# A change to a kernel

A Trainium2 kernel in Tile. Each change is traced through the code before it is run; then its result is given, and at the end why.

## The inputs

From the reference program:

~~~python
D_MODEL = 1024
BATCH = 1
SEQ = 256
DEPTH = 2
MEM_LEN = 256
CHUNK = 64
Q_BLOCK = 128
ROPE_THETA = 10000.0
EPS = 1e-6
NEG_BIG = -1e30
DIFF_HEADS = 8
DIFF_HD = 64
DIFF_VD = 2 * DIFF_HD
DIFF_W = DIFF_HEADS * DIFF_VD
LRU_W = D_MODEL
LRU_BLOCKS = 8
LRU_BW = LRU_W // LRU_BLOCKS
CONV_W = 4
RG_C = 8.0
XATTN_HEADS = 4
XATTN_HD = D_MODEL // XATTN_HEADS
XATTN_W = XATTN_HEADS * XATTN_HD
N_BRANCH = 3
D_FF = 4 * D_MODEL
IN_SPLITS = (
    2 * DIFF_HEADS * DIFF_HD,
    2 * DIFF_HEADS * DIFF_HD,
    DIFF_W,
    LRU_W,
    LRU_W,
    XATTN_W,
    N_BRANCH * D_MODEL,
)
N_IN = sum(IN_SPLITS)
DEPTH_2 = 1
HEAD_DIM = 64
N_SB = 4
N_MOBA = 4
N_FOX = 4
N_DSA = 4
BRANCH_W = 4 * HEAD_DIM
N_BRANCH_2 = 4
MOBA_BLOCK = 256
MOBA_TOPK = 3
MOBA_Q_CHUNK = 32
DSA_TOPK = 256
IDX_HEADS = 8
IDX_DIM = 32
T5_BUCKETS = 32
T5_MAX_DIST = 128
D_FF_2 = 2816
CONV_W_2 = 3
RMS_EPS = 1e-6
NEG_BIG_2 = -1e30
P_IN = int(sum(IN_SIZES))
_drawn_inputs = setup_inputs
def setup_inputs(seed=0):
    out = dict(first_inputs(seed))
    for name, value in second_inputs(seed + 1).items():
        if name != "x":
            out[name + "_2"] = value
    return out
def setup_inputs(seed=0):
    import zlib
    import numpy as np
    out = dict(_drawn_inputs(seed))
    spreads = {}
    factors = {'norm_mem': 5.793,
     'rg_ba': 5.621,
     'rg_bi': 2.695,
     'norm_mix_g_2': 6.228,
     'norm_ffn_g_2': 7.435,
     'norm_final_g_2': 8.051,
     'fox_b_f_2': 8.0,
     'conv_b_2': 28.933}
    for name, (base, spread) in spreads.items():
        noise = np.random.default_rng([zlib.crc32(name.encode()), seed]).standard_normal(out[name].shape)
        drawn = base * np.exp(spread * noise) if base else spread * noise
        out[name] = __import__('jax').numpy.asarray(drawn.astype(out[name].dtype))
    for name, factor in factors.items():
        out[name] = (out[name] * factor).astype(out[name].dtype)
    return out
~~~

## The kernel

This version passes the check below. Parts that the changes do not touch are left out, as marked.

~~~python
import math
import numpy as np
import concourse.bass as bass
import concourse.tile as tile
from concourse import mybir
F = mybir.dt.float32
FR = mybir.dt.float32r
BF = mybir.dt.bfloat16
AF = mybir.ActivationFunctionType
OP = mybir.AluOpType
AX = mybir.AxisListType
D = 1024
# ... lines 13 to 41 left out
NPAR = _param_layout()
# ... lines 43 to 76 left out
def arrays(**inp):
    g = {k: np.asarray(v) for k, v in inp.items()}
    a = {}
    par = np.zeros((128, NPAR), np.float32)
# ... lines 81 to 83 left out
    for l in range(DEPTH):
# ... lines 85 to 88 left out
        put("nme", l, _feat(g["norm_mem"][l]))
# ... lines 90 to 112 left out
    put("nm2", 0, _feat(g["norm_mix_g_2"][0]))
    put("nf2", 0, _feat(g["norm_ffn_g_2"][0]))
# ... lines 115 to 117 left out
    a["par"] = par
# ... lines 119 to 135 left out
    a["up2"] = np.ascontiguousarray(
# ... lines 137 to 145 left out
    a["memT"] = np.ascontiguousarray(g["mem"][0].T.reshape(8, 128, S).transpose(1, 0, 2))
    a.update(constants())
    return a
def plan():
# ... lines 150 to 174 left out
    out += [("up2", j) for j in range(NT2)]
# ... lines 176 to 178 left out
class Prog:
    AHEAD = 2
    STAGE = 3
    SEGS = 3
    GAP = 2
    def __init__(self, tc, A, out, pools, dbg=None):
        self.tc, self.nc, self.A, self.out, self.dbg = tc, tc.nc, A, out, dbg
        self.cp, self.wp, self.sp, self.kp, self.pp, self.dp = pools
        self.plan = plan()
        self.pos = self.dpos = self.spos = 0
        self.staged, self.split = {}, {}
        self.pend, self.light, self.heavy = [], [], []
# ... lines 191 to 216 stand in the diff
            e = n // 4 if self.spos < 4 else n
# ... lines 218 to 223 stand in the diff
        assert self.plan[self.pos] == (key, j), (self.plan[self.pos], key, j)
        r = self.split.pop(self.pos)
        self.pos += 1
        return r
    def run_light(self):
        for g in list(self.light):
            if next(g, "end") == "end":
                self.light.remove(g)
    def spawn(self, g, prio=5, gap=None):
        self.heavy.append([prio, self.clock, g, gap or self.GAP])
        self.heavy.sort(key=lambda h: h[0])
# ... lines 235 to 248 left out
            e()
    def step(self, mm, ev=None, early=False):
        if early:
            self.pump()
        self.flush()
        self.run_light()
        self.run_heavy()
# ... lines 256 to 268 stand in the diff
        def g():
            while key not in ok:
                yield
            fn()
        self.light.append(g())
    def later(self, fn, n=1):
        def g():
            for _ in range(n):
                yield
            fn()
        self.light.append(g())
# ... lines 280 to 282 left out
        mm(out, lhsT=l[0], rhs=r[1], start=False, stop=False, skip_group_check=True)
        mm(out, lhsT=l[1], rhs=r[0], start=False, stop=stop, skip_group_check=True)
    def mm_w(self, bank, w, X, nk=8, p0=0, first=True, last=True, kstride=256, c0=0):
        for k in range(nk):
            p, i = divmod(k, 2)
            r = (X[0][p0 + p][:, i, :], X[1][p0 + p][:, i, :])
            for t in range(2):
# ... lines 290 to 295 stand in the diff
            r = (w[0][:, k * cols:(k + 1) * cols], w[1][:, k * cols:(k + 1) * cols])
            for t in range(2):
# ... lines 298 to 303 stand in the diff
        if scale is None:
            nc.scalar.activation(hi, src, AF.Copy)
            nc.vector.tensor_sub(lo, src, hi.bitcast(F))
        else:
            nc.scalar.activation(hi, src, AF.Copy, scale=scale)
            nc.vector.scalar_tensor_tensor(lo, src, scale, hi.bitcast(F), op0=OP.mult, op1=OP.subtract)
        return hi, lo
    def hilo_g(self, src, gcols):
        nc = self.nc
        hi, lo = self.t(FR, name="hi"), self.t(FR, name="lo")
        for i in range(2):
            nc.scalar.activation(hi[:, i, :], src[:, i, :], AF.Copy, scale=gcols[i])
        for i in range(2):
            nc.vector.scalar_tensor_tensor(lo[:, i, :], src[:, i, :], gcols[i], hi[:, i, :].bitcast(F),
                                           op0=OP.mult, op1=OP.subtract)
        return hi, lo
    def square(self, src):
        sq = self.t(name="sq")
        self.nc.scalar.activation(sq, src, AF.Square)
        return sq
    def par(self, nm, l, j):
        o, _ = PCOLS[nm, l]
        return self.P[:, o + j:o + j + 1]
    def sumsq(self, bank, sq, first, last):
        n = sq.shape[1]
        for i in range(n):
            for t in range(2):
                self.nc.tensor.matmul(bank[:, t:t + 1], lhsT=sq[:, i, t * 128:(t + 1) * 128], rhs=self.ones,
                                      start=first and i == 0 and t == 0, stop=last and i == n - 1,
                                      skip_group_check=True)
    def fold(self, a, b=None):
        if b is None:
# ... lines 336 to 338 left out
    def rstd(self, out, src, n, inv):
        v = self.small(n, name="v")
        self.nc.vector.tensor_scalar(v, src, inv, EPS, op0=OP.mult, op1=OP.add)
        self.nc.gpsimd.tensor_tensor(out, v, self.mhalf[:, :n], op=OP.pow)
    def spread(self, bank, rs, R):
        for t in range(2):
            self.nc.tensor.transpose(bank[:, 256 + t * 128:256 + (t + 1) * 128],
                                     rs[:, t:t + 1].to_broadcast([128, 128]), self.ident)
        self.nc.scalar.activation(R, bank[:, 256:], AF.Copy)
    def normtiles(self, name):
        rs = self.cp.tile([128, 2], F, tag="rs", bufs=4, name="rs" + name)
        R = self.cp.tile([128, 256], F, tag="R", bufs=4, name="R" + name)
        return rs, R
    def dump(self, name, t, rows=128):
        if self.dbg is not None and name in self.dbg:
# ... lines 354 to 359 stand in the diff
        cst = cp.tile([128, 960], F, name="cst")
        lamv = self.t(name="lamv").rearrange("p a b -> p (a b)")
        def load_mem(ps):
            for p in ps:
                nc.sync.dma_start(out=self.mem[p], in_=A["memT"][:, 2 * p:2 * p + 2, :])
        def load_x():
            nc.sync.dma_start(out=lamv, in_=bass.AP(tensor=A["lamv"].tensor, offset=A["lamv"].offset,
# ... lines 367 to 375 stand in the diff
        self.anti = cst[:, 128:256]
        self.rope = cst[:, 256:512].rearrange("p (t c) -> p t c", t=2)
        self.causal_f = cst[:, 512:640]
        self.ones = cp.tile([128, 1], F, name="ones")
        nc.vector.memset(self.ones, 1.0)
        self.mhalf = cp.tile([128, 16], F, name="mhalf")
        nc.vector.memset(self.mhalf, -0.5)
# ... lines 383 to 387 left out
        self.zeros = cp.tile([128, 256], F, name="zeros")
        nc.gpsimd.memset(self.zeros, 0.0)
    def setup2(self):
# ... lines 391 to 395 left out
        self.neglam = cp.tile([128, 2], F, name="neglam")
        self.sublng = cp.tile([128, 2], F, name="sublng")
        pr = self.t(name="pr").rearrange("p a b -> p (a b)")
        lv = lamv.rearrange("p (l j a) -> p l j a", l=2, j=4)
        dot = self.small(4)
        for l in range(2):
            for j in range(2):
                nc.vector.tensor_mul(pr[:, :64], lv[:, l, 2 * j, :], lv[:, l, 2 * j + 1, :])
                nc.vector.tensor_reduce(dot[:, 2 * l + j:2 * l + j + 1], pr[:, :64], axis=AX.X, op=OP.add)
        ex = self.small(4)
        nc.scalar.activation(ex, dot, AF.Exp)
        for l in range(2):
# ... lines 408 to 410 left out
            nc.vector.tensor_scalar(self.sublng[:, l:l + 1], self.par("sub", l, 0), 1.0 - li, None, op0=OP.mult)
        self.hb = cp.tile([128, 2, 40], F, name="hb")
        self.sp2 = cp.tile([128, 2, 8], F, name="sp2")
        self.sp4 = cp.tile([128, 2, 8], F, name="sp4")
        for l in range(2):
            o, _ = PCOLS["bg", l]
            nc.vector.tensor_scalar(self.hb[:, l, 0:24], self.P[:, o:o + 24], 0.5, None, op0=OP.mult)
            o, _ = PCOLS["rba", l]
            nc.vector.tensor_scalar(self.hb[:, l, 24:40], self.P[:, o:o + 16], 0.5, None, op0=OP.mult)
            o, _ = PCOLS["rla", l]
            lam = self.P[:, o:o + 8]
            sp = self.small(8)
# ... lines 423 to 435 left out
    def softplus_neg(self, out, lam, n):
        nc = self.nc
        a, e, w, z = (self.small(n) for _ in range(4))
        nc.scalar.activation(a, lam, AF.Abs)
        nc.scalar.activation(e, a, AF.Exp, scale=-1.0)
        self.log1p_exp(out, e, w, z)
# ... lines 442 to 452 stand in the diff
            bank = self.ps()
            def mm(j=j, bank=bank):
                self.mm_w(bank, self.take(f"kvk{l}", j), M)
            def ev(j=j, bank=bank):
                K[j] = self.t(name="Km")
                self.nc.vector.tensor_mul(K[j], bank.rearrange("p (a b) -> p a b", a=2),
                                          self.Rm[:, None, :].to_broadcast([128, 2, 256]))
            yield mm, lambda ev=ev: self.when(self.mok, "R", ev)
    def kvv(self, l, M, V):
        for c in range(2):
            banks = [self.ps(), self.ps()]
            for half in range(2):
                def mm(c=c, half=half, banks=banks):
                    self.mm_x(banks, self.take(f"kvv{l}", 2 * c + half), M, half)
                def ev(c=c, banks=banks):
                    for t in range(2):
                        V[c, t] = self.t(name="Vm", shape=(128, 512))
                        self.nc.scalar.activation(V[c, t], banks[t], AF.Copy, scale=self.rsm[:, t:t + 1])
                yield mm, ((lambda ev=ev: self.when(self.mok, "rs", ev)) if half else None)
    def rope_ev(self, bank, t, rs, dst):
        nc = self.nc
        z = bank.rearrange("p (g h c) -> p g h c", g=8, h=2)
        cosb = self.rope[:, t, None, 0:64].to_broadcast([128, 8, 64])
        o = self.t(name="rz", shape=(128, 512))
        ov = o.rearrange("p (g h c) -> p g h c", g=8, h=2)
        r = rs[:, t:t + 1]
        m = self.t(name="rm", shape=(128, 512))
# ... lines 480 to 482 left out
        for h in range(2):
            sb = self.rope[:, t, None, 64 + 32 * h:96 + 32 * h].to_broadcast([128, 8, 32])
            nc.vector.scalar_tensor_tensor(mv[:, :, h, :], z[:, :, 1 - h, :], r, sb, op0=OP.mult, op1=OP.mult)
        nc.vector.tensor_add(o, o, m)
        def tr():
            pt = self.ps()
            for j in range(4):
                nc.tensor.transpose(pt[:, j * 128:(j + 1) * 128], o[:, j * 128:(j + 1) * 128], self.ident)
            for j in range(2):
                nc.scalar.activation(dst[j][:, :, t * 128:(t + 1) * 128],
                                     pt[:, j * 256:(j + 1) * 256].rearrange("p (a b) -> p a b", a=2), AF.Copy)
        self.later(tr, 2)
    def attn_pair(self, l, p, Q, K, V, Y):
# ... lines 496 to 498 left out
        mx, nb, ls, r = (self.sp.tile([128, 8], F, tag="at", bufs=24, name="at") for _ in range(4))
        ee, PT = {}, {}
        yb = [None]
        def scores(h):
            c0 = 4 * h
            for c in range(2):
                s = self.ps()
# ... lines 506 to 512 left out
                e = self.t(name="e", shape=(128, 512))
                for t in range(2):
                    o, n = 128 * t, 128 * (t + 1)
                    j = c0 + 2 * c + t
                    nc.vector.tensor_reduce(mx[:, j:j + 1], s[:, o:o + n], axis=AX.X, op=OP.max)
# ... lines 518 to 536 left out
        def transp(h):
            a = ee[h, 0]
            pt = self.ps()
            for j in range(3):
                nc.tensor.transpose(pt[:, j * 128:(j + 1) * 128], a[:, j * 128:(j + 1) * 128], self.ident)
            PT[h] = self.t(name="PT", shape=(128, 512))
            nc.scalar.activation(PT[h][:, :384], pt[:, :384], AF.Copy)
        def pv(h):
            if h == 0:
                yb[0] = self.ps()
# ... lines 547 to 566 left out
        sq = self.t(name="ysq", shape=(128, 512))
# ... lines 568 to 579 left out
    def mem_head(self, h, q, K, V, Y):
# ... lines 581 to 598 left out
        pt = self.ps()
# ... lines 600 to 604 left out
        nc.scalar.activation(PT, pt.rearrange("p (a b) -> p a b", a=2), AF.Copy)
        yield
        o = self.ps()
# ... lines 608 to 612 left out
        Y[h] = self.hilo(o.rearrange("p (a b) -> p a b", a=2))
    def lru_ev(self, l, p, bank, st):
# ... lines 615 to 617 left out
        for i in range(2):
            n = 2 * p + i
            nc.scalar.activation(xc[:, i, :], z[:, i, :], AF.Identity, scale=self.par("cw", l, 24 + n),
                                 bias=self.par("cb", l, n))
        for j in range(1, 4):
            for i in range(2):
                n = 2 * p + i
                nc.vector.scalar_tensor_tensor(xc[:, i, j:], z[:, i, :256 - j], self.par("cw", l, (3 - j) * 8 + n),
# ... lines 626 to 628 left out
    def lru_gates(self, l, p, st):
        nc = self.nc
        xc = st["xc", p]
        br, bi = self.ps(), self.ps()
# ... lines 633 to 639 left out
        for i in range(2):
            n = 2 * p + i
            c = slice(i * 256, (i + 1) * 256)
            nc.scalar.activation(ti[:, i, :], bi[:, c], AF.Tanh, scale=0.5, bias=self.hb[:, l, 32 + n:33 + n])
            nc.scalar.activation(s[:, i, :], br[:, c], AF.Tanh, scale=0.5, bias=self.hb[:, l, 24 + n:25 + n])
            nc.scalar.activation(a0[:, i, :], s[:, i, :], AF.Exp, scale=self.sp4[:, l, n:n + 1],
                                 bias=self.sp4[:, l, n:n + 1])
            nc.scalar.activation(s[:, i, :], s[:, i, :], AF.Tanh, scale=self.sp2[:, l, n:n + 1],
# ... lines 648 to 660 left out
    def lru_root(self, l, st):
# ... lines 662 to 664 left out
        for p in range(4):
# ... lines 666 to 671 left out
            st["Y"][p] = self.hilo(u)
    def gelu_ev(self, p, bank, st):
# ... lines 674 to 680 left out
        nc.scalar.activation(w, w, AF.Tanh, scale=math.sqrt(2.0 / math.pi))
        nc.vector.scalar_tensor_tensor(w, w, 1.0, z, op0=OP.add, op1=OP.mult)
        st["gy", p] = w
    def wstep(self, key, j, X, ev, early=False, **kw):
        bank = self.ps()
        self.step(lambda: self.mm_w(bank, self.take(key, j), X, **kw), (lambda: ev(bank)) if ev else None, early)
    def wpair(self, key, j, X, ev, early=False):
        banks = [self.ps(), self.ps()]
        def mm():
            w = [self.take(key, j), self.take(key, j + 1)]
            for p in range(4):
                for bank, ww in zip(banks, w):
                    for i in range(2):
                        k = 2 * p + i
                        r = (X[0][p][:, i, :], X[1][p][:, i, :])
                        for t in range(2):
# ... lines 697 to 702 stand in the diff
        self.step(mm, evs, early)
    def post_chunk(self, j, bank, post, box):
        b = bank.rearrange("p (a b) -> p a b", a=2)
        sq = self.square(b)
        if j < 3:
            y = box["y", j] = self.t(name="yg")
            for i in range(2):
                self.nc.scalar.activation(y[:, i, :], b[:, i, :], AF.Copy, scale=self.par(*post, 2 * j + i))
        else:
            box["y", j] = b
        self.sum_chunk(j, sq, box)
    def sum_chunk(self, j, sq, box):
        if j == 0:
            box["sq"] = sq
        elif j < 3:
            self.fold(box["sq"], sq)
            if j == 2:
                self.fold(box["sq"])
        else:
            def acc():
                bank = box["bank"] = self.ps()
                self.sumsq(bank, box["sq"][:, 0:1, :], True, False)
                self.sumsq(bank, sq, False, True)
                rs = self.cp.tile([128, 2], F, tag="rs", bufs=4, name="rsp")
                v = self.small(2, name="v")
                self.nc.vector.tensor_scalar(v, bank[:, :2], 1.0 / D, None, op0=OP.mult)
                if "q2" in box:
                    self.nc.vector.tensor_mul(v, v, box["q4"])
                self.nc.vector.tensor_scalar(v, v, EPS, None, op0=OP.add)
                self.nc.gpsimd.tensor_tensor(rs, v, self.mhalf[:, :2], op=OP.pow)
# ... lines 733 to 739 stand in the diff
        return R
    def post_norm(self, box, post, pre, nxt):
        nc = self.nc
        while "rs" not in box:
            yield
        R = self.spread_box(box)
        def grow(p, r):
            y, x, hi = box["y", p], self.X[p], nxt["hi"][p]
            if p < 3:
                t, c = y, slice(*r)
                nc.vector.tensor_mul(t[:, c, :], y[:, c, :],
                                     R[:, None, :].to_broadcast([128, r[1] - r[0], 256]))
            else:
                t, c = self.t(name="yt"), slice(*r)
                for i in range(*r):
                    nc.vector.scalar_tensor_tensor(t[:, i, :], y[:, i, :], self.par(*post, 2 * p + i), R,
                                                   op0=OP.mult, op1=OP.mult)
            nc.vector.tensor_add(x[:, c, :], x[:, c, :], t[:, c, :])
            for i in range(*r):
                nc.scalar.activation(hi[:, i, :], x[:, i, :], AF.Copy, scale=self.par(*pre, 2 * p + i))
        def low(p, r):
            for i in range(*r):
                nc.vector.scalar_tensor_tensor(nxt["lo"][p][:, i, :], self.X[p][:, i, :], self.par(*pre, 2 * p + i),
                                               nxt["hi"][p][:, i, :].bitcast(F), op0=OP.mult, op1=OP.subtract)
        for p in range(4):
            nxt["hi"].append(self.t(FR, name="hi"))
            nxt["lo"].append(self.t(FR, name="lo"))
        todo = [(0, (0, 1)), (0, (1, 2)), (1, (0, 2)), (2, (0, 2)), (3, (0, 2))]
        for n, (p, r) in enumerate(todo):
            grow(p, r)
            if n:
# ... lines 771 to 777 stand in the diff
            box.extend(sqs())
            for p in range(1, 4):
                self.fold(box[0], box[p])
            self.fold(box[0])
        self.tails.append(squares)
        yield
        yield
        bank = self.ps()
        def tail():
            self.sumsq(bank, box[0][:, 0:1, :], True, True)
            self.rstd(rs, bank[:, :2], 2, 1.0 / D)
            ok["rs"] = True
        self.tails.append(tail)
        yield
        if R is None:
            return
        def tail2():
            self.spread(bank, rs, R)
            ok["R"] = True
# ... lines 797 to 813 stand in the diff
        HH = ([], [])
        ok = {}
        self.light.append(self.norm_x(X["sq"], rs, R, ("nmp", l, HH), ok))
        XX = (X["hi"], X["lo"])
        Q, K, V = {}, {}, {}
        YA, YM, YL = {}, {}, {}
        st = {"n": 0, "Y": YL}
        for g in range(2):
            for hf in range(2):
                st["w", g, hf] = self.t(name="rgw", shape=(128, 512))
                nc.sync.dma_start(out=st["w", g, hf], in_=self.A[f"rgw{l}"][:, g, hf * 512:(hf + 1) * 512])
        for c in range(2):
            for w in range(3):
                banks = [self.ps(), self.ps()]
                for half in range(2):
                    def mm(c=c, w=w, half=half, banks=banks):
                        self.mm_x(banks, self.take(f"inq{l}", (2 * w + c) * 2 + half), XX, half)
                    def ev(c=c, w=w, banks=banks):
                        if w < 2:
                            dst = [self.t(name="qk"), self.t(name="qk")]
                            (Q, K)[w][2 * c], (Q, K)[w][2 * c + 1] = dst
                            for t in range(2):
                                self.rope_ev(banks[t], t, rs, dst)
                        else:
                            for t in range(2):
                                V[c, t] = self.t(name="V", shape=(128, 512))
                                nc.scalar.activation(V[c, t], banks[t], AF.Copy, scale=rs[:, t:t + 1])
                            for p in (2 * c, 2 * c + 1):
                                self.spawn(self.attn_pair(l, p, Q, K, V, YA), 4)
                    self.step(mm, (lambda ev=ev: self.when(ok, "rs", ev)) if half else None)
        XX = HH
        def qm_ev(j):
            def ev(bank):
                q = self.t(name="qm")
                nc.scalar.activation(q, bank.rearrange("p (a b) -> p a b", a=2), AF.Copy)
                self.spawn(self.mem_head(j, q, KM, VM, YM), 3)
            return ev
        for j in range(4):
            self.wstep(f"inw{l}", 8 + j, XX, qm_ev(j))
        for j in range(4):
            self.wstep(f"inw{l}", j, XX, lambda bank, j=j: self.lru_ev(l, j, bank, st))
        for j in range(4):
            self.wstep(f"inw{l}", 4 + j, XX, lambda bank, j=j: self.light.append(self.gelu_ev(j, bank, st)))
        if l == 1:
            self.spawn(self.t5_tables(), 9)
        acc, MH, ML = {}, {}, {}
        for b, key, Y in ((2, "pm", YM), (1, "pl", YL), (0, "pa", YA)):
            tg = {}
            def gate_ev(j, tg=tg, b=b):
                def ev(bank):
                    gz = self.t(name="gz")
                    for i in range(2):
                        n = 8 * b + 2 * j + i
                        nc.scalar.activation(gz[:, i, :], bank[:, i * 256:(i + 1) * 256], AF.Tanh, scale=0.5,
# ... lines 868 to 870 left out
            def merge_ev(j, tg=tg, b=b):
                def ev(bank):
                    bv = bank.rearrange("p (a b) -> p a b", a=2)
                    nc.vector.scalar_tensor_tensor(tg[j], tg[j], 1.0, bv, op0=OP.add, op1=OP.mult)
                    if b == 2:
                        acc[j] = tg[j]
                    else:
                        nc.vector.tensor_add(acc[j], acc[j], tg[j])
                    if b == 0:
                        MH[j], ML[j] = self.hilo(acc[j], scale=0.5)
                return ev
            for j in range(4):
                self.wstep(f"inw{l}", 12 + 4 * b + j, XX, gate_ev(j))
            self.need(Y)
            YY = ([Y[p][0] for p in range(4)], [Y[p][1] for p in range(4)])
            for j in range(4):
                self.wstep(f"{key}{l}", j, YY, merge_ev(j))
# ... lines 888 to 892 left out
        self.wpair(f"wo{l}", 0, MM, wo_ev)
        for j in range(2, 4):
            self.wstep(f"wo{l}", j, MM, wo_ev(j), True)
        nxt = {"hi": [], "lo": []}
        self.light.append(self.post_norm(box, ("nmo", l), ("nlp", l), nxt))
# ... lines 898 to 903 left out
        XX = (nxt["hi"], nxt["lo"])
        rs2 = self.cp.tile([128, 2], F, tag="rs", bufs=4, name="rs2")
        self.light.append(self.norm_x(nxt["sq"], rs2))
        AH, AL = {}, {}
        def up_ev(j):
            def ev(bank):
# ... lines 910 to 913 left out
                AH[j], AL[j] = self.hilo(rl)
            return ev
        self.wpair(f"up{l}", 0, XX, up_ev)
# ... lines 917 to 946 left out
    def t5_tables(self):
# ... lines 948 to 956 left out
        ps = self.ps()
# ... lines 958 to 962 left out
        for p in range(4):
# ... lines 964 to 968 left out
            ps = self.ps()
# ... lines 970 to 1016 left out
    def attn_out(self, st, h, PT, v):
# ... lines 1018 to 1021 left out
        if st["n"] == 4:
            st["Y"].append(self.hilo(st["o"].rearrange("p (a b) -> p a b", a=2)))
    def sb_head(self, h, Q, K, V, st):
        nc = self.nc
        s = self.ps()
        self.qk_scores(s, Q, K, h)
        self.diag(s, self.strictb)
        th, pr, E = (self.t(name="sb", shape=(128, 512)) for _ in range(3))
        nc.scalar.activation(th[:, :384], s[:, :384], AF.Tanh, scale=0.0625)
# ... lines 1031 to 1041 left out
    def fox_head(self, h, Q, K, V, c, st):
        nc = self.nc
        s = self.ps()
# ... lines 1045 to 1049 left out
        e = self.t(name="fe", shape=(128, 512))
# ... lines 1051 to 1057 left out
    def t5_head(self, h, Q, K, V, g0, add, st):
        nc = self.nc
        s = self.ps()
        if add is None:
# ... lines 1062 to 1068 left out
        e = self.t(name="te", shape=(128, 512))
# ... lines 1070 to 1078 left out
    def dsa_index(self, xq, xk, w, box):
        nc = self.nc
        acc = self.t(name="isc", shape=(128, 512))
        nc.gpsimd.memset(acc[:, 128:256], 0.0)
        nc.vector.tensor_copy(acc[:, 0:128], self.causal_f)
        nc.vector.tensor_copy(acc[:, 256:384], self.causal_f)
        for h in range(8):
            s = self.ps()
# ... lines 1087 to 1091 left out
            rl = self.t(name="rl2", shape=(128, 512))
            nc.scalar.activation(rl[:, :384], s[:, :384], AF.Relu)
            for t, o, n in self.SEG:
                nc.vector.scalar_tensor_tensor(acc[:, o:o + n], rl[:, o:o + n], w[t][:, h:h + 1], acc[:, o:o + n],
# ... lines 1096 to 1098 left out
        m8 = [self.sp.tile([128, 8], F, tag="at", bufs=24, name="m8") for _ in range(2)]
        for rnd in range(8):
            for t, o, n in self.SEG:
                nc.vector.max(out=m8[t], in_=acc[:, o:o + n])
            for t, o, n in self.SEG:
                nc.vector.match_replace(out=acc[:, o:o + n], in_to_replace=m8[t], in_values=acc[:, o:o + n],
# ... lines 1105 to 1107 left out
        add = self.t(BF, name="add", shape=(128, 512))
        nc.vector.tensor_scalar(add[:, :384], acc[:, :384], REPL, NEG, op0=OP.not_equal, op1=OP.mult)
        box["add"] = add
    def fox_cum(self, ff, c):
        nc = self.nc
        ps = self.ps()
        for t in range(2):
            nc.tensor.transpose(ps[0:4, t * 128:(t + 1) * 128], ff[t], self.ident)
        f, a, e, w, z = (self.t(name="fx", shape=(128, 512))[0:4, 0:256] for _ in range(5))
        nc.vector.tensor_scalar(f, ps[0:4, 0:256], self.foxb[0:4, 0:1], None, op0=OP.add)
        nc.scalar.activation(a, f, AF.Abs)
        nc.scalar.activation(e, a, AF.Exp, scale=-1.0)
        yield
        self.log1p_exp(a, e, w, z)
        yield
        nc.vector.scalar_tensor_tensor(a, f, 0.0, a, op0=OP.min, op1=OP.subtract)
        nc.vector.tensor_tensor_scan(c[0:4, :], a, self.zeros[0:4, :], 0.0, op0=OP.add, op1=OP.add)
    def block2(self, X):
        nc = self.nc
# ... lines 1127 to 1133 stand in the diff
        nc.sync.dma_start(out=sel, in_=self.A["cst2"][:, 768:1280])
        self.sel = sel
        self.foxb = self.cp.tile([4, 1], F, name="foxb")
        nc.sync.dma_start(out=self.foxb, in_=self.A["foxb"])
        FT, box = {}, {}
        YB = {i: [] for i in range(4)}
        BR = {i: {"Y": YB[i]} for i in range(4)}
        names = ["ixq", "kk", "dsq", "mbq", "mbk", "fxq", "fxk", "sbq", "sbk"]
        def f_ev(j):
            def ev(bank):
# ... lines 1144 to 1146 left out
                else:
                    nc.scalar.activation(o, bank.rearrange("p (a b) -> p a b", a=2), AF.Copy)
# ... lines 1149 to 1165 left out
        def tok(key, V, cols):
            banks = [self.ps(), self.ps()]
            for half in range(2):
                def ev():
                    for t in range(2):
                        V[t] = self.t(name="V2", shape=(128, 512))
                        nc.scalar.activation(V[t][:, :cols], banks[t][:, :cols], AF.Copy, scale=rs[:, t:t + 1])
                    if key == "in2b":
                        box["c"] = self.t(name="cum", shape=(128, 512))[:, 0:256]
                        self.spawn(self.fox_cum([VB[t][:, 320:324] for t in range(2)], box["c"]), 1)
                self.step(lambda: self.mm_x(banks, self.take(key, half), XX, half, cols),
                          (lambda: self.when(ok, "rs", ev)) if half else None)
        tok("in2b", VB, 332)
        for j in range(3):
            self.wstep("in2f", j, XX, lambda bank, j=j: self.when(ok, "R", lambda: f_ev(j)(bank)))
        tok("in2a", VA, 512)
        XX = HN
        for j in range(3, 9):
            self.wstep("in2f", j, XX, f_ev(j))
        tg = {}
        def gate_ev(i, j):
            def ev(bank):
                gz = self.t(name="g2")
                nc.scalar.activation(gz, bank.rearrange("p (a b) -> p a b", a=2), AF.Tanh, scale=0.5)
# ... lines 1190 to 1192 left out
        for i in (1, 2, 0, 3):
            for j in range(4):
# ... lines 1195 to 1200 left out
                self.wstep("g2", 4 * i + j, XX, gate_ev(i, j))
        assert ds_started
        acc, MH, ML = {}, {}, {}
        for n, i in enumerate((1, 2, 0, 3)):
            self.need(YB[i], 1)
            yh, yl = YB[i][0]
            banks = [self.ps() for _ in range(4)]
            def mm(i=i, banks=banks):
                w = self.take("br", i)
                for j in range(4):
                    self.mm_w(banks[j], w, ([yh], [yl]), nk=2, kstride=1024, c0=256 * j)
            def ev(i=i, n=n, banks=banks):
                for j in range(4):
# ... lines 1214 to 1216 left out
                    if n == 0:
                        acc[j] = g
                    else:
                        nc.vector.tensor_add(acc[j], acc[j], g)
                    if n == 3:
                        MH[j], ML[j] = self.hilo(acc[j], scale=0.5)
# ... lines 1223 to 1225 left out
        bk = {}
        GH, GL, HH, HL = [], [], [], []
        def add_x(j, bank, split):
            nc.vector.tensor_add(self.X[j], self.X[j], bank.rearrange("p (a b) -> p a b", a=2))
            self.sum_chunk(j, self.square(self.X[j]), bk)
            if split:
                hi, lo = self.hilo_g(self.X[j], [self.par("nf2", 0, 2 * j + i) for i in range(2)])
                GH.append(hi)
                GL.append(lo)
        self.wpair("wo2", 0, MM, lambda j: lambda bank: add_x(j, bank, True))
        for j in range(2, 4):
# ... lines 1237 to 1265 stand in the diff
                for i in range(2):
                    n = i * NT2 + j
                    nc.scalar.activation(a[:, i, :], b[:, i, :], AF.Identity, scale=self.par("cw2", 0, 88 + n),
                                         bias=self.par("cb2", 0, n))
                for d in (1, 2):
                    for i in range(2):
                        n = i * NT2 + j
                        nc.vector.scalar_tensor_tensor(a[:, i, d:], b[:, i, :256 - d],
                                                       self.par("cw2", 0, 44 * (2 - d) + n), a[:, i, d:],
                                                       op0=OP.mult, op1=OP.add)
                self.light.append(ffn_rest(j, a))
        def ffn_rest(j, a):
            yield
            p, i = divmod(j, 2)
            if i == 0:
                AH[p], AL[p] = self.t(FR, name="ah"), self.t(FR, name="al")
                pair[p] = self.t(name="vv")
            v = pair[p]
            nc.scalar.activation(a[:, 0, :], a[:, 0, :], AF.Gelu)
            nc.vector.tensor_mul(v[:, i, :], a[:, 0, :], a[:, 1, :])
            if i:
# ... lines 1287 to 1295 stand in the diff
        for c in range(4):
            bank = self.ps()
            for kc in range(3):
                key, idx, nk = (("dn2a", 2 * c + kc, 8), ("dn2b", c, 6))[kc == 2]
                self.step(lambda: self.mm_w(bank, self.take(key, idx), XX, nk=nk, p0=4 * kc, first=kc == 0,
                                            last=kc == 2),
                          (lambda bank=bank, c=c: add_x(c, bank, False)) if kc == 2 else None)
        self.settle()
        R = self.spread_box(bk)
        for p in range(4):
            for i in range(2):
                nc.vector.scalar_tensor_tensor(self.X[p][:, i, :], self.X[p][:, i, :], self.par("nfin", 0, 2 * p + i),
                                               R, op0=OP.mult, op1=OP.mult)
            nc.sync.dma_start(out=self.out[:, 2 * p:2 * p + 2, :], in_=self.X[p])
    def run(self):
        nc = self.nc
        self.setup()
        M = self.mem_split(0)
        self.rsm, self.Rm = (self.cp.tile([128, n], F, name=f"rm{n}") for n in (2, 256))
        self.mok = {}
        self.light.append(self.norm_x(lambda: [self.square(self.mem[p]) for p in range(4)], self.rsm, self.Rm,
# ... lines 1317 to 1323 stand in the diff
                X["hi"].append(hi)
                X["lo"].append(lo)
        self.later(prep, 4)
        for mm, ev in self.kvv(0, M, V0):
            self.step(mm, ev)
        for mm, ev in self.kvk(0, M, K0):
            self.step(mm, ev)
        X, K1, V1 = self.layer(0, X, K0, V0, ("nmp", 1))
        X, _, _ = self.layer(1, X, K1, V1, ("nm2", 0))
        self.block2(X)
def program(tc, A, out, dbg=None):
    with tc.tile_pool(name="cp", bufs=1) as cp, tc.tile_pool(name="wp", bufs=1) as wp, \
            tc.tile_pool(name="sp", bufs=12) as sp, tc.tile_pool(name="kp", bufs=58) as kp, \
            tc.tile_pool(name="pp", bufs=8, space=bass.MemoryType.PSUM) as pp, \
            tc.tile_pool(name="dp", bufs=1, space=bass.MemoryType.DRAM) as dp, tc.manual_schedule():
        Prog(tc, A, out, (cp, wp, sp, kp, pp, dp), dbg).run()
def kernel(**inputs):
# ... lines 1341 to 1343 left out
    feed, A = {}, {}
    for name, a in arrays(**inputs).items():
        a = np.ascontiguousarray(a)
        feed[f"in_{name}_dram"] = a
        A[name] = nc.dram_tensor(f"in_{name}_dram", a.shape, mybir.dt.from_np(a.dtype), kind="ExternalInput").ap()
    out = nc.dram_tensor("out_0_dram", (128, 8, S), F, kind="ExternalOutput").ap()
    with tile.TileContext(nc) as tc:
        program(tc, A, out)
# ... lines 1352 to 1354 left out
~~~

## The check

Each version is built for the chip and then run in the instruction-level simulator with its race detector on. The run must end, and the outputs must be finite and agree with the reference within bounds. A version can fail by a data race, a semaphore race, a deadlock, NaN or inf, wrong values, a read of memory that it has not written, or a refusal by the build. The simulator fills memory that was never written with NaN and refuses most reads of bytes that still belong to an earlier tile. Tile gives a tile its slot at its first write; tiles of one tag take their slots in the order in which the code first writes them, while other ready work may be reordered; a deadlock over slots is found when the kernel is built. The race detector takes semaphore waits and drains, with what follows from them, as order. Queue order serves between TensorE's matmuls and transposes, except in the row-tile case below; on another engine it does not order a compute instruction's write after an earlier compute instruction's read, whatever the distance. It also counts as data races, when nothing orders them, two engines on one PSUM bank and 32-partition quadrant, reads included; two matmuls from different row tiles of one tiling mode into one bank and quadrant; and two Pool instructions in which different Q7 cores both read or both write the same 16 partitions, the cores being counted from each operand's start partition. A wait on an engine's compute instruction covers its earlier compute instructions. Most reads of SBUF or PSUM bytes last written under another tensor's name are refused, padding included.

## Change 1, to the kernel above

~~~diff
--- before.py
+++ after.py
@@ -191,26 +191,32 @@
         self.clock = 0
         self.after_dma = {}
         self.tails = []
+        self.midq = []
     def t(self, dt=F, shape=(128, 2, 256), name="k2"):
         return self.kp.tile(list(shape), dt, tag="k2", name=name)
     def ps(self):
         return self.pp.tile([128, 512], F, tag="ps", name="ps")
     def small(self, n, name="sm"):
         return self.sp.tile([128, n], F, tag="sm", name=name)
+    def fetch(self, limit):
+        nc = self.nc
+        while self.dpos < min(limit, len(self.plan)):
+            key, j = self.plan[self.dpos]
+            n = self.A[key].shape[2]
+            w = self.wp.tile([128, 2048], F, tag="ws", bufs=self.STAGE, name="ws")
+            e = n // 4 if self.dpos == 0 else n
+            for o in range(0, n, e):
+                nc.sync.dma_start(out=w[:, o:o + e], in_=self.A[key][j, :, o:o + e])
+                if self.dpos == 0 and o == e:
+                    self.load_mem((1,))
+            self.staged[self.dpos] = (w, n)
+            self.dpos += 1
+            for f in self.after_dma.pop(self.dpos, []):
+                f()
     def pump(self, limit=None):
         nc = self.nc
         while self.spos < min(self.pos + self.AHEAD + 1, len(self.plan), limit or 1 << 30):
-            while self.dpos < min(self.spos + self.STAGE, len(self.plan)):
-                key, j = self.plan[self.dpos]
-                n = self.A[key].shape[2]
-                w = self.wp.tile([128, 2048], F, tag="ws", bufs=self.STAGE, name="ws")
-                for o in range(0, n, n // 4 if self.dpos == 0 else n):
-                    e = n // 4 if self.dpos == 0 else n
-                    nc.sync.dma_start(out=w[:, o:o + e], in_=self.A[key][j, :, o:o + e])
-                self.staged[self.dpos] = (w, n)
-                self.dpos += 1
-                for f in self.after_dma.pop(self.dpos, []):
-                    f()
+            self.fetch(self.spos + self.STAGE)
             w, n = self.staged.pop(self.spos)
             hi = self.wp.tile([128, 2048], FR, tag="wh", bufs=self.AHEAD + 1, name="wh")
             lo = self.wp.tile([128, 2048], FR, tag="wl", bufs=self.AHEAD + 1, name="wl")
@@ -218,6 +224,8 @@
             for o in range(0, n, e):
                 nc.scalar.activation(hi[:, o:o + e], w[:, o:o + e], AF.Copy)
                 nc.vector.tensor_sub(lo[:, o:o + e], w[:, o:o + e], hi[:, o:o + e].bitcast(F))
+                if self.spos == 0 and o == e:
+                    self.midway()
             self.split[self.spos] = (hi, lo)
             self.spos += 1
     def take(self, key, j):
@@ -256,13 +264,18 @@
         self.clock += 1
         self.pump()
         mm()
+        self.mid(2.0)
         if ev is not None:
             self.pend.append(ev)
         p, self.tails = self.tails, []
         for f in p:
             f()
+    def mid(self, part):
+        while self.midq and self.midq[0][0] <= part:
+            self.midq.pop(0)[1]()
     def settle(self):
         self.flush()
+        self.mid(2.0)
         while self.light:
             self.run_light()
     def when(self, ok, key, fn):
@@ -290,6 +303,7 @@
                 o = k * kstride + c0 + t * 128
                 self.mm3(bank[:, t * 256:(t + 1) * 256], (w[0][:, o:o + 128], w[1][:, o:o + 128]), r,
                          first and k == 0 and t == 0, last and k == nk - 1)
+            self.mid((k + 1) / nk)
     def mm_x(self, banks, w, X, half, cols=512):
         for k in range(4):
             p, i = divmod(4 * half + k, 2)
@@ -298,6 +312,7 @@
                 c = slice(t * 128, (t + 1) * 128)
                 self.mm3(banks[t][:, :cols], (X[0][p][:, i, c], X[1][p][:, i, c]), r,
                          half == 0 and k == 0, half == 1 and k == 3)
+            self.mid((k + 1) / 4)
     def hilo(self, src, scale=None, width=None, neg_ok=True):
         nc = self.nc
         hi, lo = self.t(FR, name="hi"), self.t(FR, name="lo")
@@ -354,6 +369,9 @@
             self.nc.scalar.dma_start(out=self.dbg[name], in_=t)
     def setup(self):
         nc, A, cp = self.nc, self.A, self.cp
+        warm = self.small(1, name="warm")
+        nc.vector.memset(warm, 0.0)
+        nc.scalar.activation(warm, warm, AF.Tanh)
         self.mem = [self.t(name="mem") for _ in range(4)]
         self.X = [self.t(name="x") for _ in range(4)]
         self.P = cp.tile([128, NPAR], F, name="P")
@@ -367,9 +385,11 @@
                                                     ap=[[0, 128], [1, 512]]))
             for p in range(4):
                 nc.sync.dma_start(out=self.X[p], in_=A["xT"][:, 2 * p:2 * p + 2, :])
-        nc.scalar.dma_start(out=self.P, in_=A["par"])
-        load_mem((0, 1))
+        nc.sync.dma_start(out=self.P, in_=A["par"])
+        load_mem((0,))
         self.after_dma[1] = [lambda: load_mem((2, 3))]
+        self.load_mem = load_mem
+        self.fetch(1)
         self.after_dma[2] = [lambda: nc.sync.dma_start(out=cst, in_=A["cst"])]
         self.after_dma[4] = [load_x]
         self.ident = cst[:, 0:128]
@@ -442,11 +462,13 @@
         nc.vector.tensor_scalar(a, lam, -1.0, 0.0, op0=OP.mult, op1=OP.max)
         nc.vector.tensor_add(out, out, a)
     def mem_split(self, l):
-        out = []
-        for p in range(4):
-            out.append(self.hilo_g(self.mem[p], [self.par("nme", l, 2 * p + i) for i in range(2)]))
-            if p % 2 and self.spos < 2:
-                self.pump(self.spos + 1)
+        g = lambda p: self.hilo_g(self.mem[p], [self.par("nme", l, 2 * p + i) for i in range(2)])
+        if self.spos:
+            return tuple(zip(*[g(p) for p in range(4)]))
+        out = [g(0)]
+        self.midway = lambda: out.append(g(1))
+        self.pump(1)
+        out += [g(2), g(3)]
         return tuple(zip(*out))
     def kvk(self, l, M, K):
         for j in range(4):
@@ -697,6 +719,7 @@
                             o = k * 256 + t * 128
                             self.mm3(bank[:, t * 256:(t + 1) * 256], (ww[0][:, o:o + 128], ww[1][:, o:o + 128]), r,
                                      k == 0 and t == 0, k == 7)
+                self.mid((p + 1) / 4)
         def evs():
             for i in range(2):
                 ev(j + i)(banks[i])
@@ -733,7 +756,7 @@
                 if "q2" in box:
                     self.nc.gpsimd.tensor_tensor(rs, rs, box["q2"], op=OP.mult)
                 box["rs"] = rs
-            self.later(acc)
+            self.midq.append((0.3, acc))
     def spread_box(self, box):
         R = self.cp.tile([128, 256], F, tag="R", bufs=4, name="Rp")
         self.spread(box["bank"], box["rs"], R)
@@ -771,7 +794,7 @@
                 low(*todo[n - 1])
         low(*todo[-1])
         nxt["sq"] = lambda: [self.square(self.X[p]) for p in range(4)]
-    def norm_x(self, sqs, rs, R=None, make=None, ok=None):
+    def norm_x(self, sqs, rs, R=None, make=None, ok=None, per=((0,), (), (1,), (), (2,), (), (3,))):
         box = []
         ok = {} if ok is None else ok
         def squares():
@@ -797,17 +820,28 @@
         self.tails.append(tail2)
         if make is not None:
             gn, l, HH = make
-            for p in range(4):
+            for ps in per:
                 yield
-                self.make_h(p, gn, l, R, HH)
-    def make_h(self, p, gn, l, R, HH):
-        h = self.t(name="h")
-        for i in range(2):
-            self.nc.vector.scalar_tensor_tensor(h[:, i, :], self.X[p][:, i, :], self.par(gn, l, 2 * p + i), R,
-                                                op0=OP.mult, op1=OP.mult)
-        hi, lo = self.hilo(h)
-        HH[0].append(hi)
-        HH[1].append(lo)
+                self.tails.append(lambda ps=ps: self.make_h(ps, gn, l, R, HH))
+    def make_h(self, ps, gn, l, R, HH):
+        nc = self.nc
+        prev = None
+        def low(h, hi):
+            lo = self.t(FR, name="lo")
+            nc.vector.tensor_sub(lo, h, hi.bitcast(F))
+            HH[1].append(lo)
+        for p in ps:
+            h, hi = self.t(name="h"), self.t(FR, name="hi")
+            for i in range(2):
+                nc.vector.scalar_tensor_tensor(h[:, i, :], self.X[p][:, i, :], self.par(gn, l, 2 * p + i), R,
+                                               op0=OP.mult, op1=OP.mult)
+            nc.scalar.activation(hi, h, AF.Copy)
+            HH[0].append(hi)
+            if prev is not None:
+                low(*prev)
+            prev = (h, hi)
+        if prev is not None:
+            low(*prev)
     def layer(self, l, X, KM, VM, nxt_gain):
         nc = self.nc
         rs, R = self.normtiles("x")
@@ -1127,7 +1161,7 @@
         rs, R = self.normtiles("x")
         HN = ([], [])
         ok = {}
-        self.light.append(self.norm_x(X["sq"], rs, R, ("nm2", 0, HN), ok))
+        self.light.append(self.norm_x(X["sq"], rs, R, ("nm2", 0, HN), ok, ((0, 1), (2, 3))))
         XX = (X["hi"], X["lo"])
         Rb = R[:, None, :].to_broadcast([128, 2, 256])
         sel = self.t(name="sel", shape=(128, 512))
@@ -1237,29 +1271,19 @@
             self.wstep("wo2", j, MM, lambda bank, j=j: add_x(j, bank, True), True)
         self.flush()
         def ffn_norm():
-            while "rs" not in bk:
-                yield
-            yield
             bk["R"] = self.spread_box(bk)
-            for p in (0, 2):
-                self.tails.append(lambda: [self.make_h(p + i, "nf2", 0, bk["R"], (HH, HL)) for i in range(2)])
-                yield
-        self.light.append(ffn_norm())
+            self.tails.append(lambda: self.make_h(range(4), "nf2", 0, bk["R"], (HH, HL)))
         AH, AL, pair = {}, {}, {}
         def ffn_ev(j, norm=False):
             def ev(bank):
                 if norm:
-                    self.light.append(ffn_late(j, bank))
+                    z = self.t(name="fz")
+                    nc.vector.tensor_mul(z, bank.rearrange("p (a b) -> p a b", a=2),
+                                         bk["R"][:, None, :].to_broadcast([128, 2, 256]))
+                    ffn_first(j, z)
                 else:
                     ffn_first(j, bank.rearrange("p (a b) -> p a b", a=2))
             return ev
-        def ffn_late(j, bank):
-            while "R" not in bk:
-                yield
-            z = self.t(name="fz")
-            nc.vector.tensor_mul(z, bank.rearrange("p (a b) -> p a b", a=2),
-                                 bk["R"][:, None, :].to_broadcast([128, 2, 256]))
-            ffn_first(j, z)
         def ffn_first(j, b):
             if True:
                 a = self.t(name="ca")
@@ -1287,9 +1311,10 @@
                 yield
                 nc.scalar.activation(AH[p], v, AF.Copy)
                 nc.vector.tensor_sub(AL[p], v, AH[p].bitcast(F))
-        self.wpair("up2", 0, (GH, GL), lambda j: ffn_ev(j, True))
+        self.midq.append((0.7, ffn_norm))
+        self.wpair("up2", 0, (GH, GL), lambda j: ffn_ev(j, True), True)
         for j in range(2, NT2):
-            self.wstep("up2", j, (HH, HL) if j > 5 else (GH, GL), ffn_ev(j, j <= 5))
+            self.wstep("up2", j, (HH, HL), ffn_ev(j), True)
         self.flush()
         XX = (AH, AL)
         bk = {}
@@ -1317,7 +1342,7 @@
                                       ok=self.mok))
         K0, V0 = {}, {}
         X = {"hi": [], "lo": [], "sq": lambda: [self.square(self.X[p]) for p in range(4)]}
-        self.later(self.setup2, 2)
+        self.later(self.setup2, 6)
         def prep():
             for p in range(4):
                 hi, lo = self.hilo_g(self.X[p], [self.par("nmp", 0, 2 * p + i) for i in range(2)])
~~~

### Trace

1. Hunks in order.
- `__init__` adds `midq`. The DMA loop of `pump` becomes `fetch(limit)` (tag `ws`, 3 slots), and `load_mem((1,))` is placed after the second quarter of weight 0. `pump` calls `midway()` after the second quarter of split 0.
- `step`, `settle`, `mm_w`, `mm_x` and `wpair` call `mid(part)`.
- `setup` adds `warm` (tag `sm`), moves the `P` load to the sync queue and calls `fetch(1)`.
- `mem_split` orders g(0), half of split 0, g(1), the rest of the split, g(2), g(3).
- `sum_chunk` queues `acc` at 0.3 in place of `later`.
- `norm_x` puts `make_h` in `tails` in groups `per`; `make_h` takes several p.
- `block2` passes `((0, 1), (2, 3))`. `ffn_norm` goes to `midq` at 0.7; up2 chunks from j=2 read `(HH, HL)`, all with `early`.
- `run` moves `setup2` from 2 to 6.

2. `fetch` and `setup`. `self.after_dma[1]` and `self.load_mem` are both set before `self.fetch(1)`. With dpos=0 and e=n//4, offsets 0, e, 2e, 3e are loaded, and at o==e mem[1] is issued. dpos becomes 1, and `after_dma.pop(1)` issues mem 2 and 3. `after_dma[2]` and `[4]` are set afterwards, but dpos is then only 1, so neither is missed. `pump(1)` calls `fetch(3)`: dpos reaches 2 and `cst` is issued. The first step splits spos=1 after `fetch(4)`: dpos reaches 4 and `load_x` runs. All loads are still written under their own tiles.

3. Could the sync queue block itself? The first load that needs a reused `ws` slot is index 3, waiting for split 0. Split 0 needs weight 0 only; g(0) and g(1), which sit among its instructions on ScalarE and VectorE, need `P`, mem[0] and mem[1]. All were issued before index 3, so the wait is met.

4. `midway`: is it defined when called? It runs only with `self.spos == 0 and o == e`. The first `pump` call is in `mem_split`, after the assignment; `setup` calls `fetch` alone. `out` receives g(0), g(1), g(2), g(3), in p order. A later call has `spos` nonzero and takes the plain path. Dropping the second pump loses nothing: `step` pumps up to `pos + 3`.

5. `warm`: memset by VectorE, then an in-place Tanh. The one column is written before it is read, and nobody reads the result. A `[128, 1]` SBUF operand is legal for both engines.

6. `later(self.setup2, 6)`: it yields six times and runs in the seventh `run_light`. The kvv loop gives 4 steps and kvk 4, so it runs in step 7, before `layer(0)`. kvv and kvk read `rsm`, `Rm` and `mok`, which come from `norm_x`, not `setup2`. `lamv` was loaded by step 1. `prep` at 4 uses `X` and `P` only. Nothing printed reads `hb`, `sp2` or `neglam` before the layer.

7. `norm_x` in a layer. `run_light` call 1 queues `squares`; call 2 passes; call 3 makes the bank and queues `tail`; call 4 queues `tail2` and stops at the first yield of the `per` loop. Call 5 queues (0,), call 6 (), call 7 (1,), call 9 (2,), call 11 (3,). `step` swaps `tails` after its `mm`, so p=3 is written at the end of step 11. The inq loop has 2·3·2 = 12 steps, and `XX = HH` is first read by a matmul in step 13. In `block2` the groups land in steps 5 and 6; tok 2, in2f 3 and tok 2 make 7 steps, and step 8 is the first to read `HN`. Both have at least one step in hand. `lambda ps=ps` binds each group; an empty group leaves `prev` None. `R` is written at the end of step 4, before the first use.

8. `make_h`: per p it takes h, hi, then the earlier p's lo. `HH[0]` and `HH[1]` both get p order. `hi` and `lo` are float32r tiles written as such by ScalarE and VectorE, as in `hilo`. At most one more h and hi pair is live than in the old form. In the layer the tiles are first written later than before, so the 58 `k2` slots carry less until step 11; in the FFN, GH and GL end after the first pair instead of after j=5. The full total cannot be formed from the printed lines; the growth is small.

9. `acc` in `midq`. Its producer is the j=3 event, run by `flush` at the start of the next step. In `mm_w` with nk=8, k=0 and 1 give 0.125 and 0.25, and k=2 gives 0.375, which runs `acc`. With `mm_x` it is k=1 at 0.5. The bank is another PSUM tile than the open accumulations, so its start flag clears only its own bank; the Trainium skill's PSUM page limits a `first_mm` clear to that bank and the quadrants written. `post_norm` yields until "rs" is in the box, and sees it at the next step, one earlier than with `later`. Could it spin in `settle`? `settle` runs `flush`, then `self.mid(2.0)`, then the light loop, so "rs" exists first. The box entries `q2` and `q4` are set in lines left out; this cannot be checked that far.

10. The end of `block2`: the c=3 event is run by `flush` in `settle`, `mid(2.0)` runs `acc`, and `spread_box(bk)` then finds "rs" and "bank". Closed by the added line in `settle`.

11. The FFN order. `self.flush()` before `def ffn_norm` runs the wo2 j=3 event, which appends (0.3, acc). `self.midq.append((0.7, ffn_norm))` comes after, so the queue is acc, ffn_norm. The body of `flush` is mostly left out, but its last line is `e()`. In `wpair`: p=0 gives 0.25, nothing; p=1 gives 0.5, acc; p=2 gives 0.75, ffn_norm, which reads `bk["rs"]` just set. It appends `make_h` to `tails` inside `mm`, before the swap, so HH and HL have four entries when the step ends. j=2 reads them next step. The pair's events run at that step's `flush`, when `bk["R"]` is set. `bk = {}` is rebound only after up2.

12. Could spread's wait on GpSimd's pow stall TensorE for ever? The chain is sumsq matmuls, VectorE, GpSimd, then the transposes. None needs the remaining up2 matmuls. PSUM tiles live there are the two pair banks and the one of `acc`; the wo2 banks were last read by `add_x`. Three of eight slots: no deadlock.

13. Values for j=2..5: before, `(GH, GL)` with a later multiply by R; now HH already holds x·g·R and `ffn_ev(j)` applies none. j=0 and 1 still multiply by R. The convolution bias is added after normalisation either way.

14. `early=True` in up2: pumping before `flush` splits up to `pos + 2`, three tiles in three `wh` and `wl` slots, whose earlier tile was consumed by the previous step's matmuls. The last `ffn_rest` (j=21) still writes AH[10] in the third dn2 step, before that step's `mm` with p0=8.

15. Weighing. Every new early read has its writer in place. The riskiest is `ffn_norm` reading `bk["rs"]`, closed by the `self.flush()` that puts `acc` ahead of it and by p=1 reaching 0.5. What remains is the hidden lines of the layer, where a wait on "rs" without a step or `settle` would spin, and the slot total. The forecast is a pass.

Verdict before the run: it passes the check (chance of passing: 82 in 100).

### Result

The version passed the check.

## Why change 1 passed

A near version read memory that it had not written, or went out of bounds:

~~~text
RuntimeError: Attempt to read data for sbuf tensor mem_78 (id: 8) accessed memory that's uninitialized
~~~

From that version to this one:

~~~diff
--- before.py
+++ after.py
@@ -199,20 +199,23 @@
     def small(self, n, name="sm"):
         return self.sp.tile([128, n], F, tag="sm", name=name)
+    def fetch(self, limit):
+        nc = self.nc
+        while self.dpos < min(limit, len(self.plan)):
+            key, j = self.plan[self.dpos]
+            n = self.A[key].shape[2]
+            w = self.wp.tile([128, 2048], F, tag="ws", bufs=self.STAGE, name="ws")
+            e = n // 4 if self.dpos == 0 else n
+            for o in range(0, n, e):
+                nc.sync.dma_start(out=w[:, o:o + e], in_=self.A[key][j, :, o:o + e])
+                if self.dpos == 0 and o == e:
+                    self.load_mem((1,))
+            self.staged[self.dpos] = (w, n)
+            self.dpos += 1
+            for f in self.after_dma.pop(self.dpos, []):
+                f()
     def pump(self, limit=None):
         nc = self.nc
         while self.spos < min(self.pos + self.AHEAD + 1, len(self.plan), limit or 1 << 30):
-            while self.dpos < min(self.spos + self.STAGE, len(self.plan)):
-                key, j = self.plan[self.dpos]
-                n = self.A[key].shape[2]
-                w = self.wp.tile([128, 2048], F, tag="ws", bufs=self.STAGE, name="ws")
-                for o in range(0, n, n // 4 if self.dpos == 0 else n):
-                    e = n // 4 if self.dpos == 0 else n
-                    nc.sync.dma_start(out=w[:, o:o + e], in_=self.A[key][j, :, o:o + e])
-                    if self.dpos == 0 and o == e:
-                        self.load_mem((1,))
-                self.staged[self.dpos] = (w, n)
-                self.dpos += 1
-                for f in self.after_dma.pop(self.dpos, []):
-                    f()
+            self.fetch(self.spos + self.STAGE)
             w, n = self.staged.pop(self.spos)
             hi = self.wp.tile([128, 2048], FR, tag="wh", bufs=self.AHEAD + 1, name="wh")
@@ -222,4 +225,6 @@
                 nc.scalar.activation(hi[:, o:o + e], w[:, o:o + e], AF.Copy)
                 nc.vector.tensor_sub(lo[:, o:o + e], w[:, o:o + e], hi[:, o:o + e].bitcast(F))
+                if self.spos == 0 and o == e:
+                    self.midway()
             self.split[self.spos] = (hi, lo)
             self.spos += 1
@@ -385,4 +390,5 @@
         self.after_dma[1] = [lambda: load_mem((2, 3))]
         self.load_mem = load_mem
+        self.fetch(1)
         self.after_dma[2] = [lambda: nc.sync.dma_start(out=cst, in_=A["cst"])]
         self.after_dma[4] = [load_x]
@@ -457,9 +463,11 @@
         nc.vector.tensor_add(out, out, a)
     def mem_split(self, l):
-        out = []
-        for p in range(4):
-            out.append(self.hilo_g(self.mem[p], [self.par("nme", l, 2 * p + i) for i in range(2)]))
-            if p % 2 and self.spos < 2:
-                self.pump(self.spos + 1)
+        g = lambda p: self.hilo_g(self.mem[p], [self.par("nme", l, 2 * p + i) for i in range(2)])
+        if self.spos:
+            return tuple(zip(*[g(p) for p in range(4)]))
+        out = [g(0)]
+        self.midway = lambda: out.append(g(1))
+        self.pump(1)
+        out += [g(2), g(3)]
         return tuple(zip(*out))
     def kvk(self, l, M, K):
~~~

The easiest place to break is the read of `self.mem[1]` by g(1). `setup` now loads only `load_mem((0,))`; mem[1] is issued inside the load of weight 0, under `if self.dpos == 0 and o == e`. Tile orders accesses by the sequence in which the code makes them, so that DMA must be traced before g(1).

In the passing version `self.fetch(1)` in `setup` issues it, with mem[2] and mem[3] following from `after_dma[1]`, before `mem_split` runs at all. Calling g(1) from `midway` would also come after `fetch` inside `pump(1)`; that second protection alone is not run.

The near version kept the weight-0 loads inside `pump`, and `mem_split` called `hilo_g` for p=0 and p=1 before its first pump, since `if p % 2` is true only after p=1. So mem[1] was read before any instruction wrote it. The message names `mem_78` as uninitialized; that this is the tile of p=1 is likely, because mem[0] was loaded in `setup` and mem[2] and mem[3] came with that first pump. In the kernel before the change `load_mem((0, 1))` in `setup` protected the same read.

The deciding rule, from the check and the message, is that a tile is written before it is read; no wait can be derived from a write traced later.

On a chip. No chip run of this version is shown, and a pass in the simulator leaves that open.

The trace in hindsight. The forecast was right. Step 2 decided it: it walked offsets 0, e, 2e, 3e and found mem[1] issued at o==e from `self.fetch(1)` in `setup`, and step 4 placed the first `pump`, which runs g(1), after it in `mem_split`. The closing step ranked `bk["rs"]` as riskiest, while the near run shows the mem[1] load was just as exposed.

The counts of steps 6, 7, 9, 11 and 14 agree with the code.

Step 8's slot total, step 9's `q2` and `q4`, and the body of `flush` in step 11 rested on left-out lines. The pass settles that the build found no slot deadlock, that "rs" arrives without a spin, and that the values agree within bounds in the simulator.

To carry over. When a load is moved out of setup into a lazily called prefetch, find the first call that issues it and the first read of its tile, and check that the code reaches the call first.
